# A change to a kernel

A Trainium2 kernel in Tile. Each change is traced through the code before it is run; then its result is given, and at the end why.

## The inputs

From the reference program:

~~~python
D_MODEL = 1024
BATCH = 1
SEQ = 1024
DEPTH = 2
HEAD_DIM = 64
D_MIX = D_MODEL
ATTN_WIDTH = D_MIX // 2
ATTN_Q_HEADS = ATTN_WIDTH // HEAD_DIM
ATTN_KV_HEADS = ATTN_Q_HEADS // 4
ATTN_GROUP = ATTN_Q_HEADS // ATTN_KV_HEADS
KV_WIDTH = ATTN_KV_HEADS * HEAD_DIM
WINDOW = 128
BLOCK = 128
ROPE_THETA = 500000.0
ROT_DIM = HEAD_DIM // 4
GM_WIDTH = D_MIX // 4
GM_HEADS = GM_WIDTH // HEAD_DIM
CHUNK = 128
CONV_CH = D_MIX - ATTN_WIDTH - GM_WIDTH
CONV_WIDTH = 31
CONV_PAD = CONV_WIDTH // 2
D_FF = ((8 * D_MODEL // 3 + 255) // 256) * 256
PLE_DIM = 256
EPS = 1e-6
NEG_INF = -1e30
Q_OFF = 0
K_OFF = Q_OFF + ATTN_WIDTH
V_OFF = K_OFF + KV_WIDTH
GM_OFF = V_OFF + KV_WIDTH
CONV_OFF = GM_OFF + 2 * GM_WIDTH
IN_COLS = CONV_OFF + 2 * CONV_CH
kernel_name = "hymba_style_hybrid_encoder_block"
_first_inputs = setup_inputs
_narrow_inputs = setup_inputs
~~~

The reference program's inputs, by name, type and shape:

~~~text
x: float32 [1, 1024, 1024]
p: float32 [2, 1, 1024, 256]
positions: int32 [1, 1024]
norm_mix_g: float32 [2, 1024]
w_in: float32 [2, 1024, 1792]
q_norm_g: float32 [2, 64]
k_norm_g: float32 [2, 64]
sink: float32 [2, 8]
gm_ln_g: float32 [2, 256]
gm_ln_b: float32 [2, 256]
gm_ws: float32 [2, 4, 128, 128]
gm_bs: float32 [2, 4, 128]
conv_w: float32 [2, 31, 256]
conv_b: float32 [2, 256]
conv_ln_g: float32 [2, 256]
conv_ln_b: float32 [2, 256]
out_norm_g: float32 [2, 1024]
w_out: float32 [2, 1024, 1024]
norm_ffn_g: float32 [2, 1024]
w_gate_up: float32 [2, 1024, 5632]
w_down: float32 [2, 2816, 1024]
ple_norm_g: float32 [2, 1024]
w_ple_gate: float32 [2, 1024, 1024]
w_ple_proj: float32 [2, 256, 1024]
~~~

## The kernel

This version passes the check below. Parts that the changes do not touch are left out, as marked.

~~~python
from contextlib import ExitStack
import concourse.bass as bass
import concourse.tile as tile
from concourse import mybir
from concourse.masks import make_identity
from concourse._compat import with_exitstack
F32 = mybir.dt.float32
F32R = mybir.dt.float32r
I32 = mybir.dt.int32
AF = mybir.ActivationFunctionType
ALU = mybir.AluOpType
AX = mybir.AxisListType
P = 128
S = 1024
D = 1024
NB = S // P
DEPTH = 2
NK = D // P
HD = 64
DFF = 2816
NF = DFF // P
CONV_W = 31
CONV_PAD = 15
PLE = 256
EPS = 1e-6
NEG = -1e30
K_OFF = 512
GU_OFF = 768
GV_OFF = 1024
CA_OFF = 1280
CG_OFF = 1536
INV_FREQ = (1.0, 0.1939227432012558, 0.03760603070259094, 0.007292664609849453,
            0.0014142135623842478, 0.00027424818836152554,
            5.3182957344688475e-05, 1.0313385246263351e-05)
TWO_PI_PARTS = (6.28125, 0.0019350051879882812, 3.019813448190689e-07, 1.0253376273028358e-11)
TWO_PI_ORDER = ((0, 0), (1, 0), (0, 1), (2, 0), (1, 1), (0, 2), (2, 1), (1, 2), (0, 3), (2, 2))
INV_2PI = 0.15915494309189535
MAGIC = 12582912.0
N_U = 37
N_T = 6
FG = 2
PLE_LAG = 1
N_AHEAD = 4
AHEAD = ((0, 1), (2,))
BEHIND = ((3,),)
CONV_RATE = 1.0
GM_RATE = 0.8
KV_RATE = 1.0
Q_RATE = 0.5
ATT_RATE = 1.5
ATT_EARLY = 0.3
HALF = (slice(0, 512), slice(512, 1024))
@with_exitstack
def tile_encoder_trunk(ctx: ExitStack, tc: tile.TileContext, x, p, positions, norm_mix_g, w_in,
                       q_norm_g, k_norm_g, sink, gm_ln_g, gm_ln_b, gm_ws, gm_bs, conv_w, conv_b,
                       conv_ln_g, conv_ln_b, out_norm_g, w_out, norm_ffn_g, w_gate_up, w_down,
                       ple_norm_g, w_ple_gate, w_ple_proj, out):
    nc = tc.nc
    cp = ctx.enter_context(tc.tile_pool(name="cp", bufs=1))
    sp = ctx.enter_context(tc.tile_pool(name="sp", bufs=6))
    up = ctx.enter_context(tc.tile_pool(name="up", bufs=N_U))
    tp = ctx.enter_context(tc.tile_pool(name="tp", bufs=N_T))
    wp = ctx.enter_context(tc.tile_pool(name="wp", bufs=3))
    ps_a = ctx.enter_context(tc.tile_pool(name="ps_a", bufs=3, space=bass.MemoryType.PSUM))
    ps_t = ctx.enter_context(tc.tile_pool(name="ps_t", bufs=4, space=bass.MemoryType.PSUM))
    ps_o = ctx.enter_context(tc.tile_pool(name="ps_o", bufs=1, space=bass.MemoryType.PSUM))
    dp = ctx.enter_context(tc.tile_pool(name="dp", bufs=1, space=bass.MemoryType.DRAM))
    uid = [0]
    def nm(s):
        uid[0] += 1
        return f"{s}_{uid[0]}"
    def U(name, dt=F32):
        return up.tile([P, 1024], dt, tag="u", name=nm(name))
    def T(name, dt=F32):
        return tp.tile([P, 512], dt, tag="tmp", name=nm(name))
    def BA():
        return ps_a.tile([P, 512], F32, tag="a", name=nm("pa"))
    def BO():
        return ps_o.tile([P, 512], F32, tag="o", name=nm("po"))
    def BT():
        return ps_t.tile([P, 512], F32, tag="t", name=nm("pt"))
    turn = [0]
    def BU():
        turn[0] = (turn[0] + 1) % 7
        return BT() if turn[0] % 2 else BA()
    def small(n, name="sm"):
        return sp.tile([P, n], F32, tag=f"s{n}", name=nm(name), bufs=32 if n == 4 else None)
    def f(ap):
        return ap.bitcast(F32)
    def copy_h(dst, src, scale=1.0):
        nc.scalar.activation(dst, src, AF.Copy, scale=scale)
    def sub_l(dst, src, h):
        nc.vector.tensor_tensor(out=dst, in0=src, in1=f(h), op=ALU.subtract)
    def scaled_l(dst, src, col, h):
        nc.vector.scalar_tensor_tensor(out=dst, in0=src, scalar=col, in1=f(h), op0=ALU.mult,
                                       op1=ALU.subtract)
    class Back:
        def __init__(self):
            self.jobs = []
        def add(self, gen, rate):
            self.jobs.append([gen, rate, 0.0])
            return gen
        def rate(self, gen, rate):
            for j in self.jobs:
                if j[0] is gen:
                    j[1] = rate
        def tick(self):
            for j in list(self.jobs):
                j[2] += j[1]
                while j[2] >= 1.0:
                    j[2] -= 1.0
                    if next(j[0], self) is self:
                        self.jobs.remove(j)
                        break
        def until(self, gen, cond):
            while not cond() and any(j[0] is gen for j in self.jobs):
                if next(gen, self) is self:
                    self.jobs[:] = [j for j in self.jobs if j[0] is not gen]
        def drain(self, gen=None):
            for j in list(self.jobs):
                if gen is None or j[0] is gen:
                    for _ in j[0]:
                        pass
                    self.jobs.remove(j)
    bg = Back()
    xin = []
    def x_load(c):
        raws = []
        for hb in range(2):
            raw = U("xin").rearrange("p (b m) -> p b m", b=4)
            nc.sync.dma_start(
                out=raw, in_=x[0, hb * 512:(hb + 1) * 512, c * 256:(c + 1) * 256]
                .rearrange("(b q) m -> q b m", q=P))
            raws.append(raw)
        xin.append(raws)
    rows0 = U("rows0")
    nc.scalar.dma_start(out=rows0[0:16, 0:P], in_=norm_mix_g.rearrange("l (k c) -> (l k) c", c=P))
    x_load(0)
    ident = cp.tile([P, P], F32, name="ident")
    make_identity(nc, ident)
    col_of = {"mix": (0, NK)}
    cols0 = cp.tile([P, 16], F32, name="cols0")
    pst = BT()
    nc.tensor.transpose(pst[:, 0:16], rows0[0:16, 0:P], ident[0:16, 0:16])
    nc.vector.tensor_copy(out=cols0, in_=pst[:, 0:16])
    def col(nme, layer, k):
        b, n = col_of[nme]
        c = b + layer * n + k
        return (cols0 if nme == "mix" else cols1)[:, c:c + 1]
    xd = dp.tile([NK, P, S], F32, name="xd")
    def load_w(src, shape, eng=None, heng=None):
        raw = wp.tile([P, 1024], F32, tag="raw", name=nm("raw"))
        h = wp.tile([P, 1024], F32R, tag="wh", name=nm("wh"))
        l = wp.tile([P, 1024], F32R, tag="wl", name=nm("wl"))
        a, b = shape
        nc.sync.dma_start(out=raw.rearrange("p (a b) -> p a b", a=a), in_=src)
        if heng is None:
            copy_h(h, raw)
        else:
            heng.tensor_copy(out=h, in_=raw)
        (eng or nc.vector).tensor_tensor(out=l, in0=raw, in1=f(h), op=ALU.subtract)
        return (h.rearrange("p (a b) -> p a b", a=a), l.rearrange("p (a b) -> p a b", a=a))
    def rows_of(w, r, n, c, m):
        return w[r:r + n * P, c:c + m].rearrange("(k q) m -> q k m", q=P)
    def step_mm(b, w, hl, first, last):
        wh, wl = w
        nc.tensor.matmul(b, lhsT=wh, rhs=hl[:, 0:512], start=first, stop=False)
        nc.tensor.matmul(b, lhsT=wh, rhs=hl[:, 512:1024], start=False, stop=False)
        nc.tensor.matmul(b, lhsT=wl, rhs=hl[:, 0:512], start=False, stop=last)
    def half_mm(bank, pairs, evac):
        b, n = bank(), len(pairs)
        for i, (w, hl) in enumerate(pairs):
            step_mm(b, w, hl, i == 0, i == n - 1)
            if i % 2 == 1:
                bg.tick()
        evac(b)
    class Norm:
        def __init__(self):
            self.hl = []
            st = U("st")
            self.s, self.bc = st[:, 0:512], st[:, 512:1024]
    def norm_add(n, X, nme, layer):
        m = len(n.hl)
        g = col(nme, layer, m)
        hl = U("hl", F32R)
        copy_h(hl[:, 0:512], X, g)
        scaled_l(hl[:, 512:1024], X, g, hl[:, 0:512])
        n.hl.append(hl)
        add_square(n, X, m)
    def add_square(n, X, m, eng=None):
        if m == 0:
            nc.scalar.activation(n.s, X, AF.Square)
        else:
            sq = T("sq")
            nc.scalar.activation(sq, X, AF.Square)
            (eng or nc.gpsimd).tensor_tensor(out=n.s, in0=n.s, in1=sq, op=ALU.add)
    def rsqrt_cols(dst, src, scale):
        t = small(dst.shape[-1], "ms")
        nc.vector.tensor_scalar(out=t, in0=src, scalar1=scale, scalar2=EPS, op0=ALU.mult,
                                op1=ALU.add)
        nc.gpsimd.tensor_tensor(out=dst, in0=t, in1=mhalf[:, 0:dst.shape[-1]], op=ALU.pow)
    def bcast_rows(r):
        ps = BT()
        for j in range(4):
            nc.tensor.transpose(ps[:, j * P:(j + 1) * P], r[:, j:j + 1].to_broadcast([P, P]),
                                ident)
        return ps
    def norm_end(n):
        ps = BO()
        for b in range(4):
            nc.tensor.matmul(ps[:, b:b + 1], lhsT=n.s[:, b * P:(b + 1) * P], rhs=ones, start=True,
                             stop=True)
        n.r = small(4, "rcol")
        rsqrt_cols(n.r, ps[:, 0:4], 1.0 / D)
        nc.scalar.copy(n.bc, bcast_rows(n.r))
    nrm = [Norm(), Norm()]
    w_first = [load_w(rows_of(w_in[0], 0, NK, c0, P), (NK, P)) for c0 in (CG_OFF, CA_OFF)]
    for c in range(1, 4):
        x_load(c)
    ones = cp.tile([P, 1], F32, name="ones")
    nc.vector.memset(ones, 1.0)
    par = cp.tile([P, 2], F32, name="par")
    nc.gpsimd.memset(par, 0.0)
    nc.gpsimd.memset(par[0:HD, 0:1], 1.0)
    nc.gpsimd.memset(par[HD:P, 1:2], 1.0)
    mhalf = cp.tile([P, 32], F32, name="mhalf")
    nc.vector.memset(mhalf, -0.5)
    mask = cp.tile([P, 384], F32, name="mask")
    nc.gpsimd.memset(mask, 0.0)
    nc.gpsimd.affine_select(out=mask, in_=mask, pattern=[[1, 384]], compare_op=ALU.is_ge,
                            fill=NEG, base=0, channel_multiplier=-1)
    nc.gpsimd.affine_select(out=mask, in_=mask, pattern=[[-1, 384]], compare_op=ALU.is_ge,
                            fill=NEG, base=256, channel_multiplier=1)
    rows1 = U("rows1")
    rows2 = U("rows2")
    r0 = 0
    for nme, src in (("ffn", norm_ffn_g), ("ple", ple_norm_g),
                     ("out", out_norm_g), ("cb", conv_b), ("clg", conv_ln_g),
                     ("clb", conv_ln_b)):
        n = DEPTH * src.shape[1] // P
        nc.gpsimd.dma_start(out=rows1[r0:r0 + n, 0:P],
                            in_=src.rearrange("l (k c) -> (l k) c", c=P))
        col_of[nme] = (r0, n // DEPTH)
        r0 += n
    nc.gpsimd.dma_start(out=rows1[r0:r0 + 8, 0:P], in_=gm_bs.rearrange("l h c -> (l h) c"))
    col_of["gbs"] = (r0, 4)
    r0 += 8
    n1 = r0
    nc.gpsimd.dma_start(out=rows2[0:124, 0:P],
                        in_=conv_w.rearrange("l t (c q) -> (l t c) q", q=P))
    cols1 = cp.tile([P, n1], F32, name="cols1")
    cols2 = cp.tile([P, 124], F32, name="cols2")
    qkg = cp.tile([P, DEPTH, 2, HD], F32, name="qkg")
    nsink = cp.tile([P, DEPTH, 8], F32, name="nsink")
    psink = cp.tile([P, DEPTH, 8], F32, name="psink")
    cosf = cp.tile([P, NB, 2, 8], F32, name="cosf")
    sinf = cp.tile([P, NB, 2, 8], F32, name="sinf")
    for i in range(DEPTH):
        nc.gpsimd.dma_start(out=qkg[:, i, 0, :], in_=q_norm_g[i:i + 1, :].to_broadcast([P, HD]))
        nc.gpsimd.dma_start(out=qkg[:, i, 1, :], in_=k_norm_g[i:i + 1, :].to_broadcast([P, HD]))
        nc.gpsimd.dma_start(out=psink[:, i, :], in_=sink[i:i + 1, :].to_broadcast([P, 8]))
    posi = U("posi", I32)[0:8, 0:P]
    nc.gpsimd.dma_start(out=posi, in_=positions.rearrange("o (b q) -> (o b) q", q=P))
    def setup_gen():
        pst = BO()
        nc.tensor.transpose(pst[:, 0:n1], rows1[0:n1, 0:P], ident[0:n1, 0:n1])
        nc.tensor.transpose(pst[:, 128:252], rows2[0:124, 0:P], ident[0:124, 0:124])
        nc.vector.tensor_copy(out=cols1, in_=pst[:, 0:n1])
        nc.vector.tensor_copy(out=cols2, in_=pst[:, 128:252])
        yield
        nc.vector.tensor_scalar(out=qkg[:, :, 0, :], in0=qkg[:, :, 0, :], scalar1=HD ** -0.5,
                                scalar2=None, op0=ALU.mult)
        nc.vector.tensor_scalar(out=nsink, in0=psink, scalar1=-1.0, scalar2=None, op0=ALU.mult)
        posf = U("posf")[0:8, 0:P]
        nc.vector.tensor_copy(out=posf, in_=posi)
        pst = BO()
        nc.tensor.transpose(pst[:, 0:8], posf, ident[0:8, 0:8])
        yield
        post = small(8, "post")
        nc.vector.tensor_copy(out=post, in_=pst[:, 0:8])
        freq = small(8, "freq")
        for j in range(8):
            nc.gpsimd.memset(freq[:, j:j + 1], INV_FREQ[j])
        rt = U("rt")
        ang, ka, kb, k2, red = (rt[:, i * 64:(i + 1) * 64] for i in range(5))
        v3 = lambda a: a.rearrange("p (b j) -> p b j", j=8)
        def addc(dst, src, c):
            nc.vector.tensor_scalar(out=dst, in0=src, scalar1=c, scalar2=None, op0=ALU.add)
        def reduce(n):
            nc.vector.tensor_copy(out=red, in_=ang)
            for a, b in TWO_PI_ORDER:
                if a < n:
                    nc.vector.scalar_tensor_tensor(out=red, in0=(ka, kb, k2)[a],
                                                   scalar=-TWO_PI_PARTS[b], in1=red, op0=ALU.mult,
                                                   op1=ALU.add)
        nc.vector.tensor_tensor(out=v3(ang), in0=post.unsqueeze(2).to_broadcast([P, 8, 8]),
                                in1=freq.unsqueeze(1).to_broadcast([P, 8, 8]), op=ALU.mult)
        nc.vector.tensor_scalar(out=kb, in0=ang, scalar1=INV_2PI, scalar2=None, op0=ALU.mult)
        addc(kb, kb, MAGIC * 2.0 ** 12)
        addc(kb, kb, -MAGIC * 2.0 ** 12)
        addc(ka, kb, MAGIC * 2.0 ** 20)
        addc(ka, ka, -MAGIC * 2.0 ** 20)
        nc.vector.tensor_tensor(out=kb, in0=kb, in1=ka, op=ALU.subtract)
        yield
        def sin_of(dst, shift):
            reduce(2)
            nc.vector.tensor_scalar(out=k2, in0=red, scalar1=INV_2PI, scalar2=shift, op0=ALU.mult,
                                    op1=ALU.add)
            addc(k2, k2, MAGIC)
            addc(k2, k2, -MAGIC)
            yield
            reduce(3)
            if shift:
                addc(red, red, 1.5707963267948966)
            nc.vector.tensor_scalar(out=red, in0=red, scalar1=3.1415925, scalar2=-3.1415925,
                                    op0=ALU.min, op1=ALU.max)
            nc.scalar.activation(dst, v3(red), AF.Sin)
        yield from sin_of(sinf[:, :, 1, :], 0.0)
        nc.vector.tensor_scalar(out=sinf[:, :, 0, :], in0=sinf[:, :, 1, :], scalar1=-1.0,
                                scalar2=None, op0=ALU.mult)
        yield
        yield from sin_of(cosf[:, :, 0, :], 0.25)
        nc.vector.tensor_copy(out=cosf[:, :, 1, :], in_=cosf[:, :, 0, :])
        yield
    b_first = [[BA(), BA()], [BT(), BT()]]
    def x_in(m):
        X = U("x0")
        g = col("mix", 0, m)
        for hf, sl in enumerate(HALF):
            ps = BT()
            for b in range(4):
                nc.tensor.transpose(ps[:, b * P:(b + 1) * P],
                                    xin[m // 2][hf][:, b, (m % 2) * P:(m % 2 + 1) * P], ident)
            hl = U("hl", F32R)
            copy_h(hl[:, 0:512], ps, g)
            scaled_l(hl[:, 512:1024], ps, g, hl[:, 0:512])
            nc.vector.tensor_copy(X[:, sl], ps)
            nrm[hf].hl.append(hl)
            add_square(nrm[hf], X[:, sl], m, nc.vector if m == NK - 1 else None)
        X0.append(X)
    X0 = []
    setup = setup_gen()
    x_in(0)
    for k in range(NK):
        if k + 1 < NK:
            x_in(k + 1)
        if k >= 3:
            next(setup, None)
        for (wh, wl), banks in zip(w_first, b_first):
            for hf in range(2):
                step_mm(banks[hf], (wh[:, k, :], wl[:, k, :]), nrm[hf].hl[k], k == 0, k == NK - 1)
    w_next = load_w(rows_of(w_in[0], 0, NK, CG_OFF + P, P), (NK, P))
    for m in range(NK):
        nc.sync.dma_start(out=xd[m], in_=X0[m])
    b_first.append([])
    for bank, hf in ((BA, 0), (BT, 1)):
        half_mm(bank, [((w_next[0][:, k, :], w_next[1][:, k, :]), nrm[hf].hl[k])
                       for k in range(NK)], b_first[2].append)
    for n in nrm:
        norm_end(n)
    for layer in range(DEPTH):
        for _ in setup:
            pass
        hl = [n.hl for n in nrm]
        rcol = [n.r for n in nrm]
        rbc = [n.bc for n in nrm]
        w_l = w_in[layer]
        mhl = [[None] * NK for _ in range(2)]
        def merge_out(kt, src, hf):
            g = col("out", layer, kt)
            t = mhl[hf][kt] = U("mhl", F32R)
            copy_h(t[:, 0:512], src, g)
            scaled_l(t[:, 512:1024], src, g, t[:, 0:512])
        glu, acc = [], []
        def taps(c):
            a = U("acc")
            acc.append(a)
            w0 = layer * 62 + c
            def wcol(t):
                return cols2[:, w0 + 2 * t:w0 + 2 * t + 1]
            nc.vector.tensor_scalar(out=a, in0=glu[c], scalar1=wcol(CONV_PAD),
                                    scalar2=col("cb", layer, c), op0=ALU.mult, op1=ALU.add)
            for t in range(CONV_W):
                d = t - CONV_PAD
                if d == 0:
                    continue
                lo, hi = max(0, -d), S - max(0, d)
                nc.vector.scalar_tensor_tensor(out=a[:, lo:hi], in0=glu[c][:, lo + d:hi + d],
                                               scalar=wcol(t), in1=a[:, lo:hi], op0=ALU.mult,
                                               op1=ALU.add)
                yield
        def conv_gen():
            yield from taps(0)
            yield from taps(1)
            yn = glu
            mv = sp.tile([P, 8, 2], F32, tag="cmv", name=nm("cmv"))
            for b2 in range(4):
                ps = BT()
                for b in range(2):
                    tb = b2 * 2 + b
                    for c in range(2):
                        nc.tensor.transpose(ps[:, b * 256 + c * P:b * 256 + (c + 1) * P],
                                            acc[c][:, tb * P:(tb + 1) * P], ident)
                dst = yn[b2 // 2][:, (b2 % 2) * 512:(b2 % 2 + 1) * 512]
                nc.scalar.copy(dst, ps)
                for b in range(2):
                    tb = b2 * 2 + b
                    st = sp.tile([P, 6], F32, tag="cst", name=nm("cst"))
                    nc.vector.bn_stats(out=st, in_=dst[:, b * 256:(b + 1) * 256])
                    nc.vector.bn_aggr(out=mv[:, tb, :], in_=st)
                yield
            r = small(8, "cr")
            rsqrt_cols(r, mv[:, :, 1], 1.0)
            yield
            for tb in range(NB):
                ysl = yn[tb // 4][:, (tb % 4) * 256:(tb % 4 + 1) * 256]
                nc.vector.tensor_scalar(out=ysl, in0=ysl, scalar1=mv[:, tb, 0:1],
                                        scalar2=r[:, tb:tb + 1], op0=ALU.subtract, op1=ALU.mult)
            yield
            oc = acc
            for c in range(2):
                for hb in range(2):
                    ps = BT()
                    for b in range(4):
                        nc.tensor.transpose(ps[:, b * P:(b + 1) * P],
                                            yn[hb][:, b * 256 + c * P:b * 256 + (c + 1) * P], ident)
                    nc.scalar.activation(oc[c][:, hb * 512:(hb + 1) * 512], ps, AF.Silu,
                                         bias=col("clb", layer, c), scale=col("clg", layer, c))
                    yield
            ps = BT()
            sq = []
            for c in range(2):
                sq.append(yn[c])
                nc.scalar.activation(sq[c], oc[c], AF.Square)
            yield
            nc.vector.tensor_tensor(out=sq[0], in0=sq[0], in1=sq[1], op=ALU.add)
            for b in range(NB):
                nc.tensor.matmul(ps[:, b:b + 1], lhsT=sq[0][:, b * P:(b + 1) * P], rhs=ones,
                                 start=True, stop=True)
            r = small(8, "cr2")
            rsqrt_cols(r, ps[:, 0:8], 1.0 / 256)
            yield
            for hb in range(2):
                bk = bcast_rows(r[:, hb * 4:hb * 4 + 4])
                sl = slice(hb * 512, (hb + 1) * 512)
                for c in range(2):
                    nc.vector.tensor_tensor(out=oc[c][:, sl], in0=oc[c][:, sl], in1=bk,
                                            op=ALU.mult)
                    merge_out(6 + c, oc[c][:, sl], hb)
                    yield
        def in_unit(c0, evac, banks=None):
            if banks:
                for hf, b in enumerate(banks):
                    evac(hf, b)
                return
            wh, wl = load_w(rows_of(w_l, 0, NK, c0, P), (NK, P))
            for hf in range(2):
                half_mm(BA, [((wh[:, k, :], wl[:, k, :]), hl[hf][k]) for k in range(NK)],
                        lambda b: evac(hf, b))
        for c in range(2):
            gs = [T("gs"), T("gs")]
            def ev_gate(hf, b):
                nc.vector.tensor_tensor(out=gs[hf], in0=b, in1=rbc[hf], op=ALU.mult)
                nc.scalar.activation(gs[hf], gs[hf], AF.Sigmoid)
                nc.gpsimd.tensor_tensor(out=gs[hf], in0=gs[hf], in1=rbc[hf], op=ALU.mult)
            in_unit(CG_OFF + c * P, ev_gate, b_first[2 * c] if layer == 0 else None)
            gl = U("glu")
            def ev_val(hf, b):
                nc.vector.tensor_tensor(out=gl[:, HALF[hf]], in0=b, in1=gs[hf], op=ALU.mult)
            in_unit(CA_OFF + c * P, ev_val, b_first[1] if c == 0 and layer == 0 else None)
            glu.append(gl)
            if c == 0:
                conv = bg.add(conv_gen(), CONV_RATE)
        def group(c0, evac):
            ws = [load_w(rows_of(w_l, kc * 512, 4, c0, 256), (4, 256), nc.gpsimd)
                  for kc in range(2)]
            for hb in range(2):
                banks = [BA(), BA()]
                for b in range(4):
                    o = banks[b // 2][:, (b % 2) * 256:(b % 2 + 1) * 256]
                    th, tl = (slice(p0 + b * P, p0 + (b + 1) * P) for p0 in (0, 512))
                    for k in range(NK):
                        wh, wl = (t[:, k % 4, :] for t in ws[k // 4])
                        x_ = hl[hb][k]
                        nc.tensor.matmul(o, lhsT=x_[:, th], rhs=wh, start=(k == 0), stop=False)
                        nc.tensor.matmul(o, lhsT=x_[:, th], rhs=wl, start=False, stop=False)
                        nc.tensor.matmul(o, lhsT=x_[:, tl], rhs=wh, start=False,
                                         stop=(k == NK - 1))
                        if k % 4 == 3:
                            bg.tick()
                    evac(hb, b, o)
        def gather_group(c0, func, name):
            z = [U(name), U(name)]
            def ev(hb, b, bank):
                nc.scalar.activation(z[hb][:, b * 256:(b + 1) * 256], bank, func,
                                     scale=rcol[hb][:, b:b + 1])
            group(c0, ev)
            return z
        wst = U("wst", F32R)
        def gm_weights():
            wsr = U("wsr")
            nc.scalar.dma_start(out=wsr[:, 0:512].rearrange("p (h q) -> p h q", h=4),
                                in_=gm_ws[layer].rearrange("h a b -> a h b"))
            ps = BT()
            for h in range(4):
                nc.tensor.transpose(ps[:, h * P:(h + 1) * P], wsr[:, h * P:(h + 1) * P], ident)
            copy_h(wst[:, 0:512], ps)
            sub_l(wst[:, 512:1024], ps, wst[:, 0:512])
        def gm_gen(zv, late):
            vn = []
            lng = U("lng")[:, 0:512].rearrange("p (t c) -> p t c", t=2)
            nc.scalar.dma_start(out=lng[:, 0, :],
                                in_=gm_ln_g[layer:layer + 1, :].to_broadcast([P, 256]))
            nc.scalar.dma_start(out=lng[:, 1, :],
                                in_=gm_ln_b[layer:layer + 1, :].to_broadcast([P, 256]))
            for hb in range(2):
                z3 = zv[hb].rearrange("p (b c) -> p b c", b=4)
                st = sp.tile([P, 4, 6], F32, tag="bst", name=nm("bst"))
                mv = sp.tile([P, 4, 2], F32, tag="bmv", name=nm("bmv"))
                for b in range(4):
                    nc.vector.bn_stats(out=st[:, b, :], in_=z3[:, b, :])
                    nc.vector.bn_aggr(out=mv[:, b, :], in_=st[:, b, :])
                r = small(4, "gr")
                rsqrt_cols(r, mv[:, :, 1], 1.0)
                yield
                for b in range(4):
                    nc.vector.tensor_scalar(out=z3[:, b, :], in0=z3[:, b, :],
                                            scalar1=mv[:, b, 0:1], scalar2=r[:, b:b + 1],
                                            op0=ALU.subtract, op1=ALU.mult)
                nc.gpsimd.tensor_tensor(out=z3, in0=z3,
                                        in1=lng[:, 0, :].unsqueeze(1).to_broadcast([P, 4, 256]),
                                        op=ALU.mult)
                nc.gpsimd.tensor_tensor(out=z3, in0=z3,
                                        in1=lng[:, 1, :].unsqueeze(1).to_broadcast([P, 4, 256]),
                                        op=ALU.add)
                yield
                gh, gl_ = U("gh", F32R), U("gl", F32R)
                copy_h(gh, zv[hb])
                sub_l(gl_, zv[hb], gh)
                vn.append((gh, gl_))
                yield
            while not late:
                yield
            zu, = late
            for hb in range(2):
                gh, gl_ = (t.rearrange("p (b c) -> p b c", b=4) for t in vn[hb])
                u3 = zu[hb].rearrange("p (b c) -> p b c", b=4)
                for h in range(4):
                    ps = BT()
                    o = ps[:, 0:256]
                    cs = slice(h * HD, (h + 1) * HD)
                    w_h, w_lo = wst[:, h * P:(h + 1) * P], wst[:, 512 + h * P:512 + (h + 1) * P]
                    nc.tensor.matmul(o, lhsT=w_h, rhs=gh[:, :, cs], start=True, stop=False)
                    nc.tensor.matmul(o, lhsT=w_h, rhs=gl_[:, :, cs], start=False, stop=False)
                    nc.tensor.matmul(o, lhsT=w_lo, rhs=gh[:, :, cs], start=False, stop=True)
                    nc.vector.scalar_tensor_tensor(out=u3[:, :, cs],
                                                   in0=o.rearrange("p (b c) -> p b c", b=4),
                                                   scalar=col("gbs", layer, h), in1=u3[:, :, cs],
                                                   op0=ALU.add, op1=ALU.mult)
                    yield
                sq = zv[hb]
                s4 = small(4, "gs4")
                for b in range(4):
                    nc.scalar.activation(sq[:, b * 256:(b + 1) * 256], u3[:, b, :], AF.Square,
                                         accum_out=s4[:, b:b + 1])
                r = small(4, "gr2")
                rsqrt_cols(r, s4, 1.0 / 256)
                yield
                for b in range(4):
                    nc.vector.tensor_scalar(out=u3[:, b, :], in0=u3[:, b, :],
                                            scalar1=r[:, b:b + 1], scalar2=None, op0=ALU.mult)
                for ft in range(2):
                    ps = BT()
                    for b in range(4):
                        nc.tensor.transpose(ps[:, b * P:(b + 1) * P],
                                            u3[:, b, ft * P:(ft + 1) * P], ident)
                    merge_out(4 + ft, ps, hb)
                    yield
        rqs = {}
        def head_prep(z4, nh, gi, hb, tmp, kv=None):
            n = 4 * nh
            sq = tmp[:, 0:n * HD]
            nc.scalar.activation(sq.rearrange("p (b h d) -> p b h d", b=4, d=HD), z4, AF.Square)
            ss = small(n, "ss")
            nc.vector.tensor_reduce(out=ss, in_=sq.rearrange("p (a d) -> p a d", d=HD), axis=AX.X,
                                    op=ALU.add)
            r = small(n, "hr")
            rsqrt_cols(r, ss, 1.0 / HD)
            yield
            if gi == 0:
                rqs[kv, hb] = r
            else:
                nc.vector.tensor_tensor(
                    out=z4, in0=z4,
                    in1=r.rearrange("p (b h) -> p b h", b=4).unsqueeze(3)
                    .to_broadcast([P, 4, nh, HD]), op=ALU.mult)
            g = qkg[:, layer, gi, :].unsqueeze(1).to_broadcast([P, nh, HD])
            for b in range(4):
                nc.gpsimd.tensor_tensor(out=z4[:, b], in0=z4[:, b], in1=g, op=ALU.mult)
            yield
            t1 = tmp[:, 0:n * 16].rearrange("p (b h d) -> p b h d", b=4, d=16)
            t2 = tmp[:, 512:512 + n * 16].rearrange("p (b h d) -> p b h d", b=4, d=16)
            cs = cosf[:, hb * 4:hb * 4 + 4].rearrange("p b t j -> p b (t j)")
            sn = sinf[:, hb * 4:hb * 4 + 4]
            nc.gpsimd.tensor_tensor(out=t1, in0=z4[:, :, :, 0:16],
                                    in1=cs.unsqueeze(2).to_broadcast([P, 4, nh, 16]), op=ALU.mult)
            for t in range(2):
                nc.gpsimd.tensor_tensor(
                    out=t2[:, :, :, t * 8:(t + 1) * 8],
                    in0=z4[:, :, :, (1 - t) * 8:(2 - t) * 8],
                    in1=sn[:, :, t, :].unsqueeze(2).to_broadcast([P, 4, nh, 8]), op=ALU.mult)
# ... lines 612 to 614 left out
        def kv_gen(zkv):
# ... lines 616 to 619 left out
            for hb in range(2):
# ... lines 621 to 625 left out
                sub_l(vls, vv, vhs)
                kn = z4[:, :, 0:128].rearrange("p b (h d) -> p b h d", d=HD)
                tmp = U("ktmp")
                yield from head_prep(kn, 2, 1, hb, tmp)
# ... lines 630 to 632 left out
                for h in range(2):
                    copy_h(kd[:, :, h], kn[:, :, h].unsqueeze(2).to_broadcast([P, 4, 2, HD]))
                sub_l(kl, kn, kd[:, :, :, 0, :])
                yield
                for i, dst in enumerate((khh[0], khh[1], kll)):
                    ps = BT()
                    for b in range(4):
                        src = f(kd[:, b, i]) if i < 2 else kl[:, b]
                        nc.tensor.transpose(ps[:, b * P:(b + 1) * P],
                                            src.rearrange("p t d -> p (t d)"), ident)
                    copy_h(dst[:, hb * 512:(hb + 1) * 512], ps)
                    yield
        def q_gen(kv):
            for hb in range(2):
                yield from head_prep(zqs[kv][hb].rearrange("p (b h d) -> p b h d", b=4, d=HD), 4, 0,
                                     hb, U("qtmp"), kv)
        zqs = [None, None]
        ro = {}
        merged = set()
        dens = {}
        qts = {}
        def q_split(kv, b2):
            src = zqs[kv][b2 // 2].rearrange("p (b h d) -> p b h d", b=4, d=HD)
            src = src[:, (b2 % 2) * 2:(b2 % 2) * 2 + 2]
            qs = U("qs", F32R)
# ... lines 658 to 671 left out
        def span(b):
            lo, hi = max(b - 1, 0), min(b + 1, NB - 1)
            return lo, hi - lo + 1
        class Att:
            def __init__(self, kv, b):
                self.kv, self.b = kv, b
                self.lo, self.nk = span(b)
                self.W = self.nk * P
                self.hs = slice(kv * 4, kv * 4 + 4)
            def begin(self):
                self.mx = small(4, "mx")
                self.sc = [U("sc")[:, 0:768].rearrange("p (g k) -> p g k", g=2)
                           for _ in range(2)]
            def s(self, g):
                return self.sc[g // 2][:, g % 2, 0:self.W]
            def score(self, g):
                kv, b, W = self.kv, self.b, self.W
                ks = slice(self.lo * P, self.lo * P + W)
                mo = (self.lo - (b - 1)) * P
                hr = slice(kv * HD, (kv + 1) * HD)
                ps = BT()
                lq = qts[kv, b // 2][:, (b % 2) * 512 + g * P:(b % 2) * 512 + (g + 1) * P]
# ... lines 694 to 701 left out
            def peak(self):
                hb, b4 = self.b // 4, self.b % 4
                if hb not in dens:
                    dens[hb] = (sp.tile([P, 4, 8], F32, tag="den", name=nm("den"), bufs=2),
                                sp.tile([P, 4, 8], F32, tag="es", name=nm("es"), bufs=2))
# ... lines 707 to 715 left out
            def exp(self, g):
                nc.scalar.activation(self.s(g), self.s(g), AF.Exp, bias=self.nmx[:, g:g + 1],
                                     scale=self.rq[:, g:g + 1], accum_out=self.den[:, g:g + 1])
                if g == 3:
                    nc.scalar.activation(self.es, self.es, AF.Exp)
            def turn(self, kb):
                if kb >= self.nk:
                    return
                if kb == 0:
                    self.pT = {}
                ps = BT()
                for g in range(4):
                    nc.tensor.transpose(ps[:, g * P:(g + 1) * P],
                                        self.sc[g // 2][:, g % 2, kb * P:(kb + 1) * P], ident)
                pT = self.pT[kb] = U("pT", F32R)
                copy_h(pT[:, 0:512], ps)
                sub_l(pT[:, 512:1024], ps, pT[:, 0:512])
            def value(self, kb):
                if kb >= self.nk:
                    return
                if kb == 0:
                    self.po = BO()
                vh, vl, po, pT = kvt["vh"], kvt["vl"], self.po, self.pT.pop(kb)
                vs = slice((self.lo + kb) * P + self.kv * HD, (self.lo + kb) * P + (self.kv + 1) * HD)
                nc.tensor.matmul(po[0:HD, :], lhsT=vh[:, vs], rhs=pT[:, 0:512],
                                 start=(kb == 0), stop=False)
                nc.tensor.matmul(po[0:HD, :], lhsT=vh[:, vs], rhs=pT[:, 512:1024],
                                 start=False, stop=False)
                nc.tensor.matmul(po[0:HD, :], lhsT=vl[:, vs], rhs=pT[:, 0:512],
                                 start=False, stop=(kb == self.nk - 1))
            def out(self):
                kv, b = self.kv, self.b
                if (kv, b // 4) not in ro:
                    ro[kv, b // 4] = U("ro")
                r4 = ro[kv, b // 4].rearrange("p (t b q) -> p t b q", t=2, b=4)
                p4 = self.po.rearrange("p (t e q) -> p t e q", t=2, e=2)
                for e in range(2):
                    nc.scalar.copy(r4[e * HD:(e + 1) * HD, :, b % 4, :], p4[0:HD, :, e, :])
        def merge_attn(hb):
            den, es = dens[hb]
            rd = sp.tile([P, 4, 8], F32, tag="rd", name=nm("rd"), bufs=2)
# ... lines 757 to 759 left out
            for b2 in range(2):
                nc.vector.tensor_copy(out=fx[b2].rearrange("p (b h d) -> p b h d", b=2, d=HD),
                                      in_=rd[:, b2 * 2:b2 * 2 + 2].unsqueeze(3)
                                      .to_broadcast([P, 2, 8, HD]))
            yield
            os = [ro[kt // 2, hb][:, (kt % 2) * 512:(kt % 2 + 1) * 512] for kt in range(4)]
            s, t = T("as"), T("at")
            for kt, o in enumerate(os):
# ... lines 768 to 771 left out
                nc.vector.tensor_tensor(out=o, in0=o, in1=ps, op=ALU.mult)
                nc.scalar.activation(t if kt else s, o, AF.Square)
                if kt:
                    nc.gpsimd.tensor_tensor(out=s, in0=s, in1=t, op=ALU.add)
# ... lines 776 to 790 left out
        def att_gen():
# ... lines 792 to 795 left out
            def at(i):
                return items[i] if 0 <= i < n else None
            def aside():
                while side:
                    if next(side[0], bg) is bg:
                        side.pop(0)
                    else:
                        break
            yield from q_split(0, 0)
            for t in range(n + 3):
                while zqs[at(t + 1).kv if at(t + 1) else 0] is None:
                    yield
                x, y, z, w = at(t), at(t - 1), at(t - 2), at(t - 3)
# ... lines 809 to 881 left out
        X = [[None] * NK for _ in range(2)]
        nrm = [Norm(), Norm()]
        def wo_first():
            for mp in range(4):
                wh, wl = load_w(rows_of(w_out[layer], 512, 4, mp * 256, 256), (4, 256), nc.gpsimd,
                                nc.vector)
                for m in (2 * mp, 2 * mp + 1):
                    cs = slice((m % 2) * P, (m % 2 + 1) * P)
                    xr = wp.tile([P, 1024], F32, tag="raw", name=nm("xr"))
                    nc.sync.dma_start(out=xr, in_=xd[m])
                    for hf, sl in enumerate(HALF):
                        def ev(b):
                            nc.vector.tensor_tensor(out=xr[:, sl], in0=b, in1=xr[:, sl],
                                                    op=ALU.add)
# ... lines 896 to 898 left out
        def wo_second(hf):
# ... lines 900 to 910 left out
                    def ev(b):
                        nc.vector.tensor_tensor(out=xo, in0=b, in1=xo, op=ALU.add)
                    half_mm(BA, [((wh[:, k, cs], wl[:, k, cs]), mhl[hf][k]) for k in range(4)], ev)
                    norm_add(nrm[hf], xo, "ffn", layer)
            norm_end(nrm[hf])
        nx = [None, None]
        def gate_up(fi, halves, bank, eng):
            acts, s = {}, {}
            def ff_unit(c0, evac):
                wh, wl = load_w(rows_of(w_gate_up[layer], 0, NK, c0, P), (NK, P), eng, eng and nc.vector)
                for hf in halves:
                    half_mm(bank, [((wh[:, k, :], wl[:, k, :]), nrm[hf].hl[k]) for k in range(NK)],
                            lambda b: evac(hf, b))
            def ev_gate(hf, b):
                t = s[hf] = T("sg")
                bc = nrm[hf].bc
                nc.vector.tensor_tensor(out=t, in0=b, in1=bc, op=ALU.mult)
                nc.scalar.activation(t, t, AF.Silu)
                nc.gpsimd.tensor_tensor(out=t, in0=t, in1=bc, op=ALU.mult)
            def ev_up(hf, b):
                t = s[hf]
                a = acts[hf] = U("act", F32R)
                nc.vector.tensor_tensor(out=t, in0=b, in1=t, op=ALU.mult)
                copy_h(a[:, 0:512], t)
                sub_l(a[:, 512:1024], t, a[:, 0:512])
            ff_unit(fi * P, ev_gate)
            ff_unit(DFF + fi * P, ev_up)
            return acts
        def down(fs, acts, halves, bank, eng, last):
            ws = [load_w(rows_of(w_down[layer], fi * P, 1, 0, D), (1, D), eng, eng and nc.vector)
# ... lines 941 to 947 left out
                    def ev(b):
                        nc.vector.tensor_tensor(out=xo, in0=b, in1=xo, op=ALU.add)
# ... lines 950 to 953 left out
        pend = []
        def ffn(fs, halves, bank=BU, eng=None, last=()):
            acts = [gate_up(fi, halves, bank, eng) for fi in fs]
            flush()
            pend.append((fs, acts, halves, bank, eng, last))
        def flush():
            if pend:
                a = pend.pop()
                down(*a)
                for hf in a[-1]:
                    norm_end(nx[hf])
# ... lines 965 to 975 left out
        for f0 in rest:
            ffn(range(f0, min(f0 + FG, NF)), (0, 1), last=(0,) if f0 == rest[-1] else ())
        for f0 in range(0, N_AHEAD, FG):
            ffn(range(f0, min(f0 + FG, N_AHEAD)), (1,), last=(1,) if f0 + FG >= N_AHEAD else ())
        pT = [[U("pT2", F32R) for _ in range(2)] for _ in range(2)]
        for hf in range(2):
            raw = wp.tile([P, 1024], F32, tag="raw", name=nm("pin"))
# ... lines 983 to 995 left out
        for c in range(2):
            raw = wp.tile([P, 1024], F32, tag="raw", name=nm("praw"))
# ... lines 998 to 1002 left out
        last = layer == DEPTH - 1
        nrm = [None, None]
        def ple(hf):
            n = nx[hf]
# ... lines 1007 to 1009 left out
            def finish(m, xo, cs):
                if not last:
                    nc.sync.dma_start(out=xd[m, :, HALF[hf]], in_=xo)
                    norm_add(nrm[hf], xo, "mix", layer + 1)
                    return
                o = T("o")
                ps = BT()
# ... lines 1017 to 1022 left out
            for m in range(NK):
# ... lines 1024 to 1027 left out
                def ev_gate(b):
                    nc.vector.tensor_tensor(out=s, in0=b, in1=n.bc, op=ALU.mult)
                    nc.scalar.activation(s, s, AF.Sigmoid)
                def ev_proj(b):
                    nc.vector.tensor_tensor(out=s, in0=b, in1=s, op=ALU.mult)
                bank = BA if last else BU
                half_mm(bank, [((wh[:, k, :], wl[:, k, :]), n.hl[k]) for k in range(NK)], ev_gate)
                half_mm(bank, [((pw[c][0][:, cs], pw[c][1][:, cs]), pT[hf][c]) for c in range(2)],
# ... lines 1036 to 1046 left out
_INS = ['x', 'p', 'positions', 'norm_mix_g', 'w_in', 'q_norm_g', 'k_norm_g', 'sink', 'gm_ln_g',
        'gm_ln_b', 'gm_ws', 'gm_bs', 'conv_w', 'conv_b', 'conv_ln_g', 'conv_ln_b', 'out_norm_g',
        'w_out', 'norm_ffn_g', 'w_gate_up', 'w_down', 'ple_norm_g', 'w_ple_gate', 'w_ple_proj']
_OUTS = [((1, S, D), 'float32')]
def kernel(**inputs):
# ... lines 1052 to 1058 left out
    for name in _INS:
        a = _np.ascontiguousarray(inputs[name])
        arrays[f"in_{name}_dram"] = a
        args.append(nc.dram_tensor(f"in_{name}_dram", a.shape, _mybir.dt.from_np(a.dtype),
                                   kind="ExternalInput").ap())
    for i, (shape, dtype) in enumerate(_OUTS):
        dt = _mybir.dt.from_np(_np.dtype(dtype))
        args.append(nc.dram_tensor(f"out_{i}_dram", shape, dt, kind="ExternalOutput").ap())
    with _tile.TileContext(nc, schedule_with_timeline_sim=True) as tc:
        tile_encoder_trunk(tc, *args)
    r = _run(nc, [arrays], core_ids=[0])
    return r.results[0]["out_0_dram"]
~~~

## The check

Each version is built for the chip and then run in the instruction-level simulator with its race detector on. The run must end, and the outputs must be finite and agree with the reference within bounds. A version can fail by a data race, a semaphore race, a deadlock, NaN or inf, wrong values, a read of memory that it has not written, or a refusal by the build. The simulator fills memory that was never written with NaN and refuses most reads of bytes that still belong to an earlier tile. Tile gives a tile its slot at its first write; tiles of one tag take their slots in the order in which the code first writes them, while other ready work may be reordered; a deadlock over slots is found when the kernel is built. The race detector takes semaphore waits and drains, with what follows from them, as order. Queue order serves between TensorE's matmuls and transposes, except in the row-tile case below; on another engine it does not order a compute instruction's write after an earlier compute instruction's read, whatever the distance. It also counts as data races, when nothing orders them, two engines on one PSUM bank and 32-partition quadrant, reads included; two matmuls from different row tiles of one tiling mode into one bank and quadrant; and two Pool instructions in which different Q7 cores both read or both write the same 16 partitions, the cores being counted from each operand's start partition. A wait on an engine's compute instruction covers its earlier compute instructions. Most reads of SBUF or PSUM bytes last written under another tensor's name are refused, padding included.

## Change 1, to the kernel above

~~~diff
--- before.py
+++ after.py
@@ -36,7 +36,7 @@
 TWO_PI_ORDER = ((0, 0), (1, 0), (0, 1), (2, 0), (1, 1), (0, 2), (2, 1), (1, 2), (0, 3), (2, 2))
 INV_2PI = 0.15915494309189535
 MAGIC = 12582912.0
-N_U = 37
+N_U = 38
 N_T = 6
 FG = 2
 PLE_LAG = 1
@@ -84,7 +84,7 @@
         turn[0] = (turn[0] + 1) % 7
         return BT() if turn[0] % 2 else BA()
     def small(n, name="sm"):
-        return sp.tile([P, n], F32, tag=f"s{n}", name=nm(name), bufs=32 if n == 4 else None)
+        return sp.tile([P, n], F32, tag=f"s{n}", name=nm(name), bufs=28 if n == 4 else 4)
     def f(ap):
         return ap.bitcast(F32)
     def copy_h(dst, src, scale=1.0):
@@ -219,10 +219,6 @@
         x_load(c)
     ones = cp.tile([P, 1], F32, name="ones")
     nc.vector.memset(ones, 1.0)
-    par = cp.tile([P, 2], F32, name="par")
-    nc.gpsimd.memset(par, 0.0)
-    nc.gpsimd.memset(par[0:HD, 0:1], 1.0)
-    nc.gpsimd.memset(par[HD:P, 1:2], 1.0)
     mhalf = cp.tile([P, 32], F32, name="mhalf")
     nc.vector.memset(mhalf, -0.5)
     mask = cp.tile([P, 384], F32, name="mask")
@@ -393,7 +389,7 @@
             yield from taps(0)
             yield from taps(1)
             yn = glu
-            mv = sp.tile([P, 8, 2], F32, tag="cmv", name=nm("cmv"))
+            mv = sp.tile([P, 8, 2], F32, tag="cmv", name=nm("cmv"), bufs=1)
             for b2 in range(4):
                 ps = BT()
                 for b in range(2):
@@ -405,7 +401,7 @@
                 nc.scalar.copy(dst, ps)
                 for b in range(2):
                     tb = b2 * 2 + b
-                    st = sp.tile([P, 6], F32, tag="cst", name=nm("cst"))
+                    st = sp.tile([P, 6], F32, tag="cst", name=nm("cst"), bufs=4)
                     nc.vector.bn_stats(out=st, in_=dst[:, b * 256:(b + 1) * 256])
                     nc.vector.bn_aggr(out=mv[:, tb, :], in_=st)
                 yield
@@ -515,8 +511,8 @@
                                 in_=gm_ln_b[layer:layer + 1, :].to_broadcast([P, 256]))
             for hb in range(2):
                 z3 = zv[hb].rearrange("p (b c) -> p b c", b=4)
-                st = sp.tile([P, 4, 6], F32, tag="bst", name=nm("bst"))
-                mv = sp.tile([P, 4, 2], F32, tag="bmv", name=nm("bmv"))
+                st = sp.tile([P, 4, 6], F32, tag="bst", name=nm("bst"), bufs=2)
+                mv = sp.tile([P, 4, 2], F32, tag="bmv", name=nm("bmv"), bufs=2)
                 for b in range(4):
                     nc.vector.bn_stats(out=st[:, b, :], in_=z3[:, b, :])
                     nc.vector.bn_aggr(out=mv[:, b, :], in_=st[:, b, :])
~~~

### Trace

1. Hunks in order.
 - `N_U` 37 to 38: pool `up`, tag `u`, one more slot of 4096 bytes per partition.
 - `small`: tag `s4` goes from 32 to 28 slots, and `s8`, `s16` and any other size from the pool's 6 to 4.
 - `par` and its three Pool memsets are removed from `cp`.
 - `cmv` goes from 6 to 1, `cst` from 6 to 4, `bst` from 6 to 2, `bmv` from 6 to 2. No index, shape or PSUM bank changes.

2. Does it still fit? The sum is close, so it is done in bytes per partition, with each small tile rounded up to 32.
 - `up`: 38 x 4096 = 155648. `tp`: 6 x 2048 = 12288. `wp`: three tags x 3 x 4096 = 36864. Together 204800.
 - `cp`: ident 512, cols0 64, cols1 (n1 = 16+16+16+4+4+4+8 = 68 columns, 272) 288, cols2 512, ones 32, mhalf 128, mask 1536, qkg 1024, nsink 64, psink 64, cosf 512, sinf 512. Together 5248.
 - `sp`: s4 28 x 32 = 896, s8 4 x 32 = 128, s16 4 x 64 = 256, cmv 64, cst 4 x 32 = 128, bst 2 x 96 = 192, bmv 2 x 32 = 64, and den, es, rd 3 x 2 x 128 = 768. Together 2496.
 - Total 212544. The Trainium skill's SBUF page gives 224 KiB less a 16 KiB descriptor scratch, 208 KiB = 212992. That leaves 448 bytes.
 - Rounding to 128 bytes instead would put the old version at 200704 + 5760 + 9472 = 215936, over the limit, and that version builds. The finer rounding is therefore the right one. Unseen lines of `peak` or `merge_attn` could hold a further small tag, which cannot be counted here. On the printed tiles it fits.

3. Who reads `par`? A search of the printed lines finds only its allocation and its memsets. Norms use `ones`, `rsqrt_cols` uses `mhalf`, transposes use `ident`. The left-out lines of `q_split`, `score` and `kv_gen` could name it; that is not guessed at. The removed block was three Pool memsets, whose only target was `par`; `mhalf` and `mask` have their own writers, so no printed reader loses a producer.

4. `s16`: can four slots starve the query path? `head_prep` with nh = 4 has n = 16. Its first writes are `ss` by the tensor_reduce, then `t` in `rsqrt_cols`, then `r` by the Pool pow. For gi == 0 `rqs[kv, hb] = r` keeps `r` until the exps with `scale=self.rq`.
 - Prep (0,0): ss0, t0, r0; r0 stays.
 - Prep (0,1): at t1 the live tiles are r0, ss1, t1 = 3; at r1 they are r0, t1, r1 = 3.
 - Prep (1,0): at t2 they are r0, r1, ss2, t2 = 4; at r2 they are r0, r1, t2, r2 = 4. Both fit.
 - Prep (1,1): ss3 takes the fourth slot beside r0, r1, r2. Then t3 would be a fifth live tile and must wait until r0 is released. Six slots did not need this.

5. Is that wait a cycle? r0's last reader belongs to kv 0, blocks 0 to 3. Those items use q of kv 0, the keys, the values, and r0. None uses r3 or a later `s16` tile.
 - Slots come from a free pool, so only a release matters, not ring position. Other ready work may overtake t3; only later `s16` first writes stand behind it.
 - Does t3 pin `u` slots? `qtmp` of prep (1,1) is read by the reduce into ss3, which has happened. Its rope writes t1 and t2 depend on `z4` times `g`; the multiplication by `r` is in the else branch and is skipped for gi == 0. So `qtmp` and the rope proceed without r3.
 - Only the items of kv 1, blocks 4 to 7, need r3. `yield from q_split(0, 0)` starts with kv 0, and the item order itself is in left-out lines; in either natural order, kv outer or block outer, kv 0 blocks 0 to 3 come before the first item that needs r3. `sc` and `pT` for them are first written earlier in tag order.
 - Once r0 is free: r1, r2, ss3, t3 = 4, then r1, r2, t3, r3 = 4. The wait costs time only. Layer 1's prep meets released tiles from layer 0.

6. `s8` with four: setup uses post and freq, both dead after `ang`. In a layer the key prep uses ss, t, r, with at most two at once, and r is read by the following multiply. Conv holds `cr` or `cr2` across yields, plus a short `t`. Worst interleaving: cr2, ss, t = 3, then cr2, t, r = 3. That is under four.

7. `s4` with 28. At most two mix `rcol`, two `ffn` rcols and two of the next norm = 6. Attention keeps four items in flight (x, y, z, w), each with `mx` and whatever small tiles `peak` adds; even four each gives 16. Together that is 22. The exact number in `peak` is not visible.

8. `cmv` with one: `mv` is allocated once per `conv_gen`, one per layer. Its readers are `rsqrt_cols` and eight tensor_scalars in the same generator. Layer 1's first bn_aggr waits for layer 0's readers, none of which depends on layer 1.

9. `cst` with four: per block one bn_stats write and one bn_aggr read directly behind it, eight blocks. Block 4 takes the slot of a finished block. `bst` and `bmv` with two: hb 0 and hb 1 take one each; in layer 1 the hb 0 pair needs layer 0's pair released, whose last readers are its own bn_aggr and z3 tensor_scalars. No tile of these tags feeds back to an earlier one.

10. Earlier reuse raises a race question: DVE's bn_stats may rewrite a slot that bn_aggr read. The release depends on every accessor and Tile emits the waits for it, so the smaller distance is covered. Contents: each `st` is written in full before its bn_aggr, and `mv` slices 0 to 7 are written before `mv[:, :, 1]` is read, so no NaN shows.

11. `N_U` at 38 only relaxes tag `u`. More slots can change the order of ready work, but the dependences are the same and no hand-made wait relies on timing.

12. Weighing. Nothing printed fails with certainty. The riskiest change is `s16` at four slots, where t3 must wait for r0; it closes by `if gi == 0: rqs[kv, hb] = r`, which keeps r3 out of everything but late kv 1 items. Next come the 448 spare bytes and a possible unseen use of `par`. The forecast is that the version builds and agrees with the reference.

Verdict before the run: it passes the check (chance of passing: 76 in 100).

### Result

The version passed the check.

## Why change 1 passed

A near version was refused by the build:

~~~text
ValueError: Not enough space for pool "wp" with 36 kb per partition, max_allocated=0 in MemoryType.SB. There was 35.0625 kb per partition left
  Pool allocated at kernel.py:63
  line 1068, in kernel: tile_encoder_trunk(tc, *args)
~~~

From that version to this one:

~~~diff
--- before.py
+++ after.py
@@ -85,5 +85,5 @@
         return BT() if turn[0] % 2 else BA()
     def small(n, name="sm"):
-        return sp.tile([P, n], F32, tag=f"s{n}", name=nm(name), bufs=32 if n == 4 else None)
+        return sp.tile([P, n], F32, tag=f"s{n}", name=nm(name), bufs=28 if n == 4 else 4)
     def f(ap):
         return ap.bitcast(F32)
@@ -220,8 +220,4 @@
     ones = cp.tile([P, 1], F32, name="ones")
     nc.vector.memset(ones, 1.0)
-    par = cp.tile([P, 2], F32, name="par")
-    nc.gpsimd.memset(par, 0.0)
-    nc.gpsimd.memset(par[0:HD, 0:1], 1.0)
-    nc.gpsimd.memset(par[HD:P, 1:2], 1.0)
     mhalf = cp.tile([P, 32], F32, name="mhalf")
     nc.vector.memset(mhalf, -0.5)
@@ -394,5 +390,5 @@
             yield from taps(1)
             yn = glu
-            mv = sp.tile([P, 8, 2], F32, tag="cmv", name=nm("cmv"))
+            mv = sp.tile([P, 8, 2], F32, tag="cmv", name=nm("cmv"), bufs=1)
             for b2 in range(4):
                 ps = BT()
@@ -406,5 +402,5 @@
                 for b in range(2):
                     tb = b2 * 2 + b
-                    st = sp.tile([P, 6], F32, tag="cst", name=nm("cst"))
+                    st = sp.tile([P, 6], F32, tag="cst", name=nm("cst"), bufs=4)
                     nc.vector.bn_stats(out=st, in_=dst[:, b * 256:(b + 1) * 256])
                     nc.vector.bn_aggr(out=mv[:, tb, :], in_=st)
@@ -516,6 +512,6 @@
             for hb in range(2):
                 z3 = zv[hb].rearrange("p (b c) -> p b c", b=4)
-                st = sp.tile([P, 4, 6], F32, tag="bst", name=nm("bst"))
-                mv = sp.tile([P, 4, 2], F32, tag="bmv", name=nm("bmv"))
+                st = sp.tile([P, 4, 6], F32, tag="bst", name=nm("bst"), bufs=2)
+                mv = sp.tile([P, 4, 2], F32, tag="bmv", name=nm("bmv"), bufs=2)
                 for b in range(4):
                     nc.vector.bn_stats(out=st[:, b, :], in_=z3[:, b, :])
~~~

The risk is space. `N_U = 38` adds 4096 bytes per partition. The message gives `wp` 36 kb wanted and 35.0625 kb left, a shortfall of 960 bytes.

The differing lines return, at 32-byte padding:
- `par`: 32
- `s4`: 128
- `s8`: 64
- `s16`: 128
- `cmv`: 320
- `cst`: 64
- `bst`: 384
- `bmv`: 128

Together that is 1248 bytes, so 288 remain. No single line covers 960. The deciding rule is the builder's space check, from the message. The 208 KiB limit is the Trainium skill's SBUF size, and the printed tiles agree with it to 160 bytes.

The smaller counts must not starve a tag. The tightest printed case is `s16`. Three `rqs` tiles plus `ss` fill four slots, so the fourth prep's `t` waits for a release. `if gi == 0:` only stores `r`, so the later `z4` work of that prep does not need it. The pass shows that no slot cycle exists. The exact attention order is in left-out lines.

`cmv` has one tile per `conv_gen`, and `bst` and `bmv` have two per `gm_gen`, so one layer fits its slots. `par` has no printed reader.

On a chip. No chip run of this version is shown, and a pass in the simulator leaves that open.

The trace in hindsight. The forecast was right, and step 2 decided it: the space sum with 32-byte padding.

Step 2 is off in "That leaves 448 bytes". The message puts the near version 960 bytes over; less 1248, that leaves 288. Its printed tiles do add up to 212544; the 160 bytes between 448 and 288 are not in the printed tiles. Step 12 repeats "448 spare bytes".

Steps 4 and 5 took the item order and `self.rq` from left-out lines, and step 7's total of 22 was a guess. The pass settles the deadlock doubts and any unseen use of `par`. It does not confirm those live counts.

To carry over. When a large pool slot is paid for by trimming small tags, add both sides in bytes at the builder's padding, then count for each trimmed tag the tiles held at once and check that what frees them does not need a later tile of that tag.
